# A change to a kernel

A Trainium2 kernel in raw Bass. Each change is traced through the code before it is run; then its result is given, and at the end why.

## The inputs

From the reference program:

~~~python
D_MODEL = 1024
BATCH = 1
SEQ = 256
DEPTH = 1
ML_HEADS = 4
ML_HEAD_DIM = 256
ML_W = ML_HEADS * ML_HEAD_DIM
ML_CHUNK = 64
SC_W = D_MODEL
CONV_K = 3
SB_HEADS = 16
SB_HEAD_DIM = 64
SB_W = SB_HEADS * SB_HEAD_DIM
SB_BLOCK = 128
N_BRANCH = 3
D_FF = 4 * D_MODEL
EPS = 1e-6
SPLIT_SIZES = (ML_W, ML_W, ML_W, ML_W, ML_HEADS, ML_HEADS,
               SC_W, SC_W, SC_W,
               SB_W, SB_W, SB_W,
               D_MODEL, D_MODEL, D_MODEL)
N_IN = sum(SPLIT_SIZES)
LRU_WIDTH = D_MODEL // 4
LRU_BLOCKS = 4
LRU_BLOCK_W = LRU_WIDTH // LRU_BLOCKS
LRU_CONV = 4
LRU_C = 8.0
GLA_HEADS = 4
GLA_DV = (D_MODEL // 4) // GLA_HEADS
GLA_DK = GLA_DV // 2
GLA_GATE_RANK = 16
GLA_TAU = 16.0
GLA_CHUNK = 64
MOBA_HEADS = 8
MOBA_DH = (D_MODEL // 2) // MOBA_HEADS
MOBA_BLOCK = 256
MOBA_TOPK = 3
MOBA_Q_CHUNK = 128
REL_BUCKETS = 32
REL_MAX_DIST = 128
D_FF_2 = -(-8 * D_MODEL // (3 * 256)) * 256
GLA_QK_W = GLA_HEADS * GLA_DK
GLA_V_W = GLA_HEADS * GLA_DV
RMS_EPS = 1e-6
def setup_inputs(seed=0):
    out = dict(first_inputs(seed))
    for name, value in second_inputs(seed + 1).items():
        if name != "x":
            out[name + "_2"] = value
    return out
def setup_inputs(seed=0):
    import zlib
    import numpy as np
    out = dict(_drawn_inputs(seed))
    spreads = {}
    factors = {'ml_norm_g': 4.042,
     'post_mix_norm_2': 3.472,
     'pre_ffn_norm_2': 3.398,
     'post_ffn_norm_2': 17.692,
     'lru_conv_b_2': 2.773,
     'lru_ba_2': 64.0,
     'lru_bx_2': 58.444,
     'gla_gate_b_2': 8.0,
     'gla_norm_2': 5.184,
     'rel_bias_2': 2.998}
    for name, (base, spread) in spreads.items():
        noise = np.random.default_rng([zlib.crc32(name.encode()), seed]).standard_normal(out[name].shape)
        drawn = base * np.exp(spread * noise) if base else spread * noise
        out[name] = __import__('jax').numpy.asarray(drawn.astype(out[name].dtype))
    for name, factor in factors.items():
        out[name] = (out[name] * factor).astype(out[name].dtype)
    return out
~~~

## The kernel

This version passes the check below. Parts that the changes do not touch are left out, as marked.

~~~python
from contextlib import ExitStack
import concourse.bass as bass
import concourse.mybir as mybir
F32 = mybir.dt.float32
F32R = mybir.dt.float32r
ALU = mybir.AluOpType
ACT = mybir.ActivationFunctionType
AX = mybir.AxisListType
P = 128
T = 256
TT = T // P
D = 1024
KD = D // P
NG = 512
UK = 4
EPS = 1e-6
MASKED = -1e30
ML_H, ML_D = 4, 256
SB_H, SB_D = 16, 64
CONV_K = 3
D_FF = 4 * D
# ... lines 22 to 41 left out
BUCKETS = 32
ROOT_FLOOR = 2.0 ** -100
GELU_C = 2.0 * (2.0 / 3.141592653589793) ** 0.5
# ... lines 45 to 51 stand in the diff
        ("gla_norm_2", 2)]
V_AT = {}
V_ROWS = 0
# ... lines 55 to 60 stand in the diff
        for j in range(2):
            g.append((f"{name}{j}", weight, [(col + j * NG, NG)], k, act, form))
    halves("sbq", "w_in", C_SBQ, "xT", "feat")
    halves("sbk", "w_in", C_SBK, "xT", "feat")
    halves("sbv", "w_in", C_SBV, "xT", "tok")
# ... lines 66 to 93 left out
GROUPS = plan_groups()
G_AT = {grp[0]: n for n, grp in enumerate(GROUPS)}
UNITS = [(n, k, min(UK, grp[3] - k)) for n, grp in enumerate(GROUPS) for k in range(0, grp[3], UK)]
# ... lines 97 to 118 left out
TURNS = [("x", KD, "norm_mix_g"), ("yml", KD, "ml_norm_g"), ("merged", KD, None),
# ... lines 120 to 133 left out
def build(nc, dram, out):
    ctx = ExitStack()
    def sb(name, shape, dt=F32, stack=None, side="left"):
        return (stack or ctx).enter_context(nc.sbuf_tensor(name, shape, dt, side=side))
    def sem(name):
        return ctx.enter_context(nc.semaphore(name))
    whi = sb("whi", [P, PARTS, UK, NG], F32R)
    wlo = sb("wlo", [P, PARTS, UK, NG], F32R)
    xT = sb("xT", [P, KD, 2, T], F32R)
    xT_hi, xT_lo = xT[:, :, 0, :], xT[:, :, 1, :]
    LC = LRU_W // P
# ... lines 145 to 154 stand in the diff
    root = sb("root", [P, 4], side="right")
    minus_rstd = sb("minus_rstd", [P, TT], side="right")
    row_sq = sb("row_sq", [P, T], side="right")
    factor3 = sb("factor3", [P, TT], side="right")
    mhalf = sb("mhalf", [P, 1], side="right")
    sel_r = sb("sel_r", [SPLIT_AT + ML_H, ML_H * P], F32R, side="right")
    m_parts = sb("m_parts", [SPLIT_AT + ML_H, T], F32R, side="right")
    up_scale = sb("up_scale", [P, TT], side="right")
# ... lines 163 to 169 stand in the diff
    mlkT = sb("mlkT", [P, KD, T], stack=area)
    area.close()
    ymlT_hi = sb("ymlT_hi", [P, KD, T], F32R, stack=mix)
    ymlT_lo = sb("ymlT_lo", [P, KD, T], F32R, stack=mix)
    ysbT_hi = sb("ysbT_hi", [P, KD, T], F32R, stack=mix)
    ysbT_lo = sb("ysbT_lo", [P, KD, T], F32R, stack=mix)
# ... lines 176 to 203 left out
    sbv = sb("sbv", [P, TT, D], stack=area)
    area.close()
    cT = sb("cT", [P, KD, T], stack=mix)
    zT = sb("zT", [P, KD, T + CONV_K - 1], stack=mix)
    conv = sb("conv", [P, 4, T], stack=mix)
    sb("pad0", [P, KD * T - KD * (CONV_K - 1) - 4 * T], stack=mix)
# ... lines 210 to 216 stand in the diff
    ml_sq = sb("ml_sq", [P, TT, ML_H], stack=mix)
    ml_ms = sb("ml_ms", [P, TT, ML_H], stack=mix)
    ml_rstd = sb("ml_rstd", [P, TT, ML_H], stack=mix)
    mix.close()
# ... lines 221 to 266 left out
    acc = ctx.enter_context(nc.psum_tensor("acc", [P, 2, 2, NG], F32))
    spare = ctx.enter_context(nc.psum_tensor("m", [P, 4, NG], F32))
    M = [spare[:, i, :] for i in range(4)]
    def banks(name):
# ... lines 271 to 279 stand in the diff
    read_act, read_dve = sem("read_act"), sem("read_dve")
    turned, turn_hi, turn_lo = sem("turned"), sem("turn_hi"), sem("turn_lo")
    tile_done = sem("tile_done")
    mean_ready, root_ready = sem("mean_ready"), sem("root_ready")
    sq_act, rstd_ready, factor_ready = sem("sq_act"), sem("rstd_ready"), sem("factor_ready")
    diag_ready, row_made, row_ready = sem("diag_ready"), sem("row_made"), sem("row_ready")
    bank_squared = sem("bank_squared")
# ... lines 287 to 294 stand in the diff
        sem(n) for n in ("rows_ready", "e_ready", "scans_ready"))
    cols_turned, c_ready, floor_ready = sem("cols_turned"), sem("c_ready"), sem("floor_ready")
    sums_ready, sb_hi, sb_lo = sem("sums_ready"), sem("sb_hi"), sem("sb_lo")
    sb_z, sb_log, sb_t, sb_tm, sb_r, sb_a, sb_am, sb_av, sb_y = (
        sem(n) for n in ("sb_z", "sb_log", "sb_t", "sb_tm", "sb_r", "sb_a", "sb_am", "sb_av", "sb_y"))
    sb_y_hi = sem("sb_y_hi")
    ml_s, ml_w, ml_wm, ml_p, ml_num, ml_y, ml_ss, ml_rs, yml_ready = (
        sem(n) for n in ("ml_s", "ml_w", "ml_wm", "ml_p", "ml_num", "ml_y", "ml_ss", "ml_rs", "yml_ready"))
    ysc_hi, ysc_lo = sem("ysc_hi"), sem("ysc_lo")
    a_hi, a_lo = sem("a_hi"), sem("a_lo")
    mb_exp, mb_inv_ready, mb_y_hi = sem("mb_exp"), sem("mb_inv_ready"), sem("mb_y_hi")
    mb_s, mb_logit, mb_max_ready, mb_e, mb_pt, mb_p, mb_av, mb_y = (
        sem(n) for n in ("mb_s", "mb_logit", "mb_max_ready", "mb_e", "mb_pt", "mb_p", "mb_av", "mb_y"))
    g_sets, glr_turned, glr_ready, g_gate, g_ln, g_min, g_cum, g_exp, g_qk, g_at, g_atc, g_atm = (
        sem(n) for n in ("g_sets", "glr_turned", "glr_ready", "g_gate", "g_ln", "g_min", "g_cum", "g_exp",
                         "g_qk", "g_at", "g_atc", "g_atm"))
    kl_turned, kl_ready, g_kv, g_state, g_o, g_osq, g_oss, g_rs, g_y, g_sig = (
        sem(n) for n in ("kl_turned", "kl_ready", "g_kv", "g_state", "g_o", "g_osq", "g_oss", "g_rs", "g_y",
                         "g_sig"))
    l_conv, l_gates, l_sig, l_exp, l_m2, l_mult, l_y, l_hi, l_lo, l_gin, l_gel, l_lam, l_sp, l_spn = (
        sem(n) for n in ("l_conv", "l_gates", "l_sig", "l_exp", "l_m2", "l_mult", "l_y", "l_hi", "l_lo",
                         "l_gin", "l_gel", "l_lam", "l_sp", "l_spn"))
    rest_out, up_squared, up_scaled, dn_scaled = (
        sem(n) for n in ("rest_out", "up_squared", "up_scaled", "dn_scaled"))
    gate2_ready, sig2_ready, act2_ready = sem("gate2_ready"), sem("sig2_ready"), sem("act2_ready")
    act2_hi, act2_lo = sem("act2_hi"), sem("act2_lo")
    weights = {n: dram[n] for n in dram}
    by_distance = nc.dram_tensor("by_distance", (1, MB_H * 2 * T), F32, kind="Internal").ap()
    by_query = nc.dram_tensor("by_query", (P, MB_H * 2 * T), F32, kind="Internal").ap()
    def land_count(u):
        return 16 * sum(len(GROUPS[UNITS[v][0]][2]) for v in range(u % LANDS, u + 1, LANDS))
# ... lines 326 to 338 stand in the diff
            if u >= LANDS:
                sp.wait_ge(lo_ready, u - LANDS + 1)
            at = 0
            if u == 0:
                (col, w), = segs
                for half, sem_of in enumerate((half_in, landed[0])):
# ... lines 345 to 352 stand in the diff
                sp.dma_start(land[:, u % LANDS, 0:m, at:at + w],
                             src[k * P:(k + m) * P, col:col + w].rearrange("(k p) n -> p k n", p=P)
                             ).then_inc(landed[u % LANDS], 16)
                at += w
# ... lines 357 to 366 stand in the diff
            if u == 5:
                sp.wait_ge(tab_ready, 1)
                sp.dma_start(by_distance.rearrange("a (h j) -> (a h) j", h=MB_H), tab[:]).then_inc(tab_out, 16)
            if u == SB0:
                sp.wait_ge(tab_out, 16)
                sp.dma_start(by_query, by_distance.to_broadcast([P, MB_H * 2 * T])).then_inc(copies_out, 16)
            if u == FIRST_U["up1"]:
                sp.wait_ge(turn_lo, TURN_AT["merged"] + 4)
                sp.wait_ge(turn_hi, TURN_AT["merged"] + 4)
                sp.dma_start(gain_a[:], dram["norm_final_g"].to_broadcast([P, D])).then_inc(gain_in, 16)
            if u == B2 + 4:
                sp.wait_ge(factor_ready, 1)
                sp.dma_start(gw2[:], dram["gla_gate_w2_2"]).then_inc(late_in, 16)
                for i, name in enumerate(("lru_wa_2", "lru_wx_2")):
                    for c in range(LC):
                        sp.dma_start(wab[:, i, c, :], dram[name][2 * c:2 * c + 2].rearrange("b i j -> (b i) j")
                                     ).then_inc(late_in, 16)
            if u == B2 + 5:
                sp.dma_start(gain_b[:], dram["post_mix_norm_2"].to_broadcast([P, D])).then_inc(gain_in, 16)
            if u == B2 + 9:
                sp.wait_ge(copies_out, 16)
# ... lines 388 to 393 left out
            if u == FIRST_U["dn0"]:
                sp.wait_ge(gained, 4)
                sp.dma_start(gain_b[:], dram["post_ffn_norm_2"].to_broadcast([P, D])).then_inc(gain_in, 16)
        for t in range(TT):
            for i, (c0, c1) in enumerate(STORES):
                sp.wait_ge(x_part, TT * len(PIECES) + len(STORES) * t + i + 1)
                sp.dma_start(out[t * P:(t + 1) * P, c0:c1], x_tok[:, t, c0:c1]).then_inc(stored, 16)
        sp.wait_ge(stored, 16 * TT * len(STORES))
    LATE = 16 * (1 + 2 * LC)
    @block.tensor
    def _(pe):
        mm = nc.tensor.matmul
# ... lines 406 to 434 left out
        def product(u, between):
            n, k0, m = UNITS[u]
            name, _, _, kk, act, form = GROUPS[n]
# ... lines 438 to 445 left out
            for k in range(m):
                if k == 0:
                    pe.wait_ge(lo_ready, u + 1)
# ... lines 449 to 451 left out
                if k % 2 == 0:
                    wait_operand(name, act, k0 + k + 2)
# ... lines 454 to 460 left out
                else:
                    for c in range(w // P):
                        to = acc[:, n % 2, c // 2, (c % 2) * T:(c % 2 + 1) * T]
                        cs = slice(c * P, (c + 1) * P)
                        mm(to, whi[:, s, k, cs], xh[:, k0 + k, :], start=first and c % 2 == 0, stop=False,
                           skip_group_check=True)
                        mm(to, whi[:, s, k, cs], xl[:, k0 + k, :], start=False, stop=False,
                           skip_group_check=True)
                        last = mm(to, wlo[:, s, k, cs], xh[:, k0 + k, :], start=False, stop=end,
                                  skip_group_check=True)
            last.then_inc(units_done, 1)
        def group_read(n):
            for eng, seen in (("act", read_act), ("dve", read_dve)):
                if eng in readers(GROUPS[n][0]):
                    pe.wait_ge(seen, reads_before(n, eng))
        def whole_product(u, between):
            n, k0, m = UNITS[u]
            name, _, _, kk, act, _ = GROUPS[n]
            s, to = u % PARTS, banks(name)
            if k0 == 0:
                group_read(n - 2)
# ... lines 482 to 485 left out
            if k0 == 0 and name in ("up0", "gu1"):
                older = n % 2
# ... lines 488 to 494 stand in the diff
                    wait_operand(name, act, k0 + k + 1)
# ... lines 496 to 506 stand in the diff
            def over(k, weight, moving, opens=False, ends=False):
                for c in range(NG // P):
                    to = acc[:, 0, c // 2, (c % 2) * T:(c % 2 + 1) * T]
                    last = mm(to, weight[:, s, k, c * P:(c + 1) * P], moving[:, k0 + k, :],
                              start=opens and c % 2 == 0, stop=ends, skip_group_check=True)
                return last
            for b in range(UK // 2):
                if b == 0:
                    pe.wait_ge(half_hi, u + 1)
                else:
                    pe.wait_ge(hi_ready, u + 1)
                pe.wait_ge(turn_hi, k0 // 2 + b + 1)
                for k in (2 * b, 2 * b + 1):
                    over(k, whi, xT_hi, opens=k0 + k == 0)
                pe.wait_ge(turn_lo, k0 // 2 + b + 1)
                for k in (2 * b, 2 * b + 1):
                    over(k, whi, xT_lo)
                if u == 0 and b == 0:
# ... lines 525 to 532 stand in the diff
            last.then_inc(units_done, 1)
        def tile_product(u, t):
            n, k0, m = UNITS[u]
            name, _, _, kk, act, _ = GROUPS[n]
            xh, xl = lhs_of(act)
            s, ts, to = u % PARTS, slice(t * P, (t + 1) * P), acc[:, n % 2, t, :]
            pe.wait_ge(hi_ready, u + 1)
            pe.wait_ge(lo_ready, u + 1)
            for k in range(m):
                end = k0 + k == kk - 1
                wait_operand(name, act, k0 + k + 1)
# ... lines 544 to 547 left out
        def turn_tiles():
            for t in range(TT):
                for b in range(2):
# ... lines 551 to 555 left out
                    last.then_inc(turned, 1)
# ... lines 557 to 561 left out
        def first_gated(u, between):
            n, k0, m = UNITS[u]
# ... lines 564 to 583 left out
            for k in range(m):
                if k == 0 and first_unit:
                    pe.wait_ge(half_lo, 2)
                elif k == (m // 2 if first_unit else 0):
                    pe.wait_ge(lo_ready, u + 1)
                last = over(k, wlo, xT_hi, ends=k0 + k == KD - 1)
            last.then_inc(units_done, 1)
        def turn(stage, src, col0=0, bank=0, half=None):
            _, kk, _ = [s for s in TURNS if s[0] == stage][0]
            if TURN_AT[stage]:
                pe.wait_ge(turn_lo, TURN_AT[stage])
            for b in range(kk // 2) if half is None else (2 * half, 2 * half + 1):
                for i in range(2):
                    for t in range(TT):
                        k = 2 * b + i
                        last = nc.tensor.transpose(M[bank + b][:, (i * TT + t) * P:(i * TT + t + 1) * P],
                                                   src[:, t, col0 + k * P:col0 + (k + 1) * P], ident)
                last.then_inc(turned, 1)
# ... lines 602 to 607 left out
        def sb_scores(h):
            if h == 0:
                pe.wait_ge(read_dve, reads_before(G_AT["sbv1"], "dve"))
                pe.wait_ge(tab_ready, 1)
# ... lines 612 to 621 left out
            for i in range(2):
                hs = slice(SB_D * i, SB_D * (i + 1))
                mm(M[(h + i) % 4][:, T:T + P], sbkT[hs, c, P:T], sbqT[hs, c, P:T], start=False, stop=True,
                   skip_group_check=True).then_inc(sb_z, 1)
# ... lines 626 to 658 left out
        def ml_scores(h):
# ... lines 660 to 666 left out
            for i in range(2):
                c = 2 * h + i
                mm(s[:, 0:T], mlkT[:, c, 0:P], mlqT[:, c, :], start=i == 0, stop=i == 1, skip_group_check=True)
                mm(s[:, T:T + P], mlkT[:, c, P:T], mlqT[:, c, P:T], start=False, stop=i == 1,
                   skip_group_check=True)
# ... lines 672 to 705 left out
        def mb_values(p):
# ... lines 707 to 712 left out
            for i in range(2):
                vs = slice((2 * p + i) * MB_D, (2 * p + i + 1) * MB_D)
                mm(to[MB_D * i:MB_D * (i + 1), 0:T], mbv[:, 0, vs], mbp[:, p % 2, i, 0:T], start=True, stop=False,
                   skip_group_check=True)
# ... lines 717 to 727 left out
        def gla_gate():
            pe.wait_ge(late_in, LATE)
# ... lines 730 to 751 left out
        def gla_values():
            pe.wait_ge(g_state, 1)
            pe.wait_ge(g_atm, 1)
            for t in range(TT):
# ... lines 756 to 761 left out
                for h in range(GLA_H):
                    hs = slice(h * GLA_DV, (h + 1) * GLA_DV)
                    last = mm(to[:, hs], gattn[:, h, t, :], gv[:, t, hs], start=False, stop=True,
                              skip_group_check=True)
            last.then_inc(g_o, 1)
        def lru_gates():
            pe.wait_ge(l_conv, 1)
            pe.wait_ge(late_in, LATE)
            pe.wait_ge(row_ready, 2)
            for i in range(2):
                for c in range(LC):
                    for b in range(2):
                        bs = slice(64 * b, 64 * b + 64)
                        last = mm(M[2 * i + b][bs, c * T:(c + 1) * T], wab[bs, i, c, :], lw[bs, 0, c, :],
                                  start=True, stop=True)
# ... lines 777 to 793 stand in the diff
                turn("merged", tok, half=0)
            if (u, k) == (FIRST_U["out0"], 2):
                pe.wait_ge(read_dve, reads_before(G_AT["psc1"], "dve"))
                turn("merged", tok, half=1)
            if (u, k) == (LAST_U["out1"], 2):
                pe.wait_ge(read_dve, reads_before(G_AT["out0"], "dve"))
                turn("h2", x_tok, half=0)
            if (u, k) == (FIRST_U["up0"], 2):
                pe.wait_ge(read_dve, reads_before(G_AT["out1"], "dve"))
                turn("h2", x_tok, half=1)
            if (u, k) == (LAST_U["down1"], 2):
                pe.wait_ge(xg_ready, 1)
                turn("h3", tok, half=0)
# ... lines 807 to 813 stand in the diff
                spread(1, "h3")
            if (u, k) == (FIRST_U["gu0"], 2):
                pe.wait_ge(x_part, TT * len(PIECES))
                turn("h4", x_tok, half=1)
# ... lines 818 to 856 left out
        for u in range(NU):
# ... lines 858 to 867 left out
            elif whole(name):
                whole_product(u, between)
            elif name == "gu0":
                first_gated(u, between)
            elif u < 2:
                first_product(u)
# ... lines 874 to 880 stand in the diff
            if u == U_IF:
                if_gates()
            if u == U_IF + 6:
# ... lines 884 to 907 left out
    def _(act):
        steps = [0]
        squares_done = [0]
        activate = nc.scalar.activation
        def link(ins):
            steps[0] += 1
            ins.then_inc(act_step, 1)
            act.wait_ge(act_step, steps[0])
        def split(u):
# ... lines 917 to 923 left out
            activate(whi[:, u % PARTS, 0:m, 0:w], land[:, u % LANDS, 0:m, 0:w], ACT.Copy).then_inc(hi_ready, 1)
        def square(j, src, junk, halves):
            for t in range(TT):
                cols = slice(halves[0] * NG, (halves[-1] + 1) * NG)
                ins = activate(junk, src[:, t, cols], ACT.Square, scale=D ** -0.5,
                               accum_out=squares[:, j, halves[0], t:t + 1])
# ... lines 930 to 932 left out
            ins.then_inc(sq_act, 1)
            act.wait_ge(sq_act, squares_done[0])
        def turn_split(stage, hi, k_to=0, bank=0, half=None, only=None):
            _, kk, gain = [s for s in TURNS if s[0] == stage][0]
            more = 2 if stage == "h4" else 0
            for b in only or (range(kk // 2) if half is None else (2 * half, 2 * half + 1)):
                act.wait_ge(turned, TURN_AT[stage] + b + 1 + more)
                if gain is None:
                    last = activate(hi[:, k_to + 2 * b:k_to + 2 * b + 2, :],
                                    M[bank + b][:, :].rearrange("p (k t) -> p k t", k=2), ACT.Copy)
                else:
                    for i in range(2):
                        g = V_AT[gain] + 2 * b + i
                        last = activate(hi[:, k_to + 2 * b + i, :], M[bank + b][:, i * T:(i + 1) * T], ACT.Copy,
                                        scale=vecs[:, g:g + 1])
                last.then_inc(turn_hi, 1)
        def tile_splits():
            g = V_AT["pre_ffn_norm_2"]
            for t in range(TT):
                for b in range(2):
                    act.wait_ge(turned, TURN_AT["h4"] + 2 * t + b + 1)
# ... lines 954 to 960 left out
        def tile_square(name, t):
# ... lines 962 to 968 left out
            activate(tok[:, t, half * NG:(half + 1) * NG], acc[:, G_AT[name] % 2, t, :], ACT.Square,
                     scale=D ** -0.5 if j == 4 else dn_scale[:, t:t + 1],
                     accum_out=squares[:, j, half, t:t + 1]).then_inc(bank_squared, 1)
# ... lines 972 to 989 left out
        def sb_leading(h):
# ... lines 991 to 993 left out
            activate(sbw_hi[:, h % 2], sbw[:, h % 2], ACT.Copy).then_inc(sb_hi, 1)
# ... lines 995 to 999 left out
        def sb_result(h):
            act.wait_ge(sb_av, h // 2 + 1)
            activate(ysbT_hi[:, h // 2, :], M[h % 4][:, 0:T], ACT.Copy).then_inc(sb_y_hi, 1)
# ... lines 1003 to 1008 left out
        def ml_squares(h):
            act.wait_ge(ml_y, h + 1)
            for t in range(TT):
                last = activate(sbw[:, t, 0:T], mlo[:, t, h * ML_D:(h + 1) * ML_D], ACT.Square,
                                accum_out=ml_sq[:, t, h:h + 1])
            last.then_inc(ml_ss, 1)
            act.wait_ge(ml_ss, h + 1)
        def mb_exps(p):
            act.wait_ge(mb_max_ready, p + 1)
            for i in range(2):
                s, h = mbs[:, p % 2, i], 2 * p + i
                activate(s[:, 0:P], s[:, 0:P], ACT.Exp, bias=mb_max[:, h, 0:1], accum_out=mb_sum[:, h, 0:1])
                last = activate(s[:, P:3 * P], s[:, P:3 * P], ACT.Exp, bias=mb_max[:, h, 1:2],
                                accum_out=mb_sum[:, h, 1:2])
# ... lines 1023 to 1030 left out
        def mb_weights(p):
# ... lines 1032 to 1034 left out
            activate(mbp[:, p % 2], spare[:, 2:4, 0:3 * P], ACT.Copy).then_inc(mb_p, 1)
        def mb_leading(p):
            act.wait_ge(mb_av, p + 1)
            activate(y2T_hi[:, LC + 2 + p, :], M[(2, 2, 0, 1)[p]][:, 0:T], ACT.Copy).then_inc(mb_y_hi, 1)
# ... lines 1039 to 1044 left out
        def gla_exps():
            act.wait_ge(g_cum, 1)
            activate(gla[:, 3], gla[:, 1], ACT.Exp).then_inc(g_exp, 1)
            activate(gla[:, 4], gla[:, 1], ACT.Exp, scale=-1.0).then_inc(g_exp, 1)
# ... lines 1049 to 1056 left out
        def gla_squares():
            act.wait_ge(g_o, 1)
            activate(gsq.rearrange("p a b -> p (a b)"), M[3][:, :], ACT.Square).then_inc(g_osq, 1)
        def lru_log():
            lam = vecs[:, V_AT["lru_lambda_2"]:V_AT["lru_lambda_2"] + LC]
            link(activate(lamb[:, 0], lam, ACT.Abs))
            activate(lamb[:, 1], lamb[:, 0], ACT.Exp, scale=-1.0).then_inc(l_lam, 1)
# ... lines 1064 to 1072 left out
        def lru_gelu():
            act.wait_ge(l_gin, 1)
            activate(lw[:, 8], lw[:, 6], ACT.Sigmoid, scale=GELU_C).then_inc(l_gel, 1)
# ... lines 1076 to 1086 left out
        def lru_result():
            act.wait_ge(l_y, 1)
            activate(y2T_hi[:, 0:LC, :], lw[:, 7], ACT.Copy).then_inc(l_hi, 1)
        def up_leading(name):
            j = int(name[2:])
            act.wait_ge(up_squared, j + 1)
            activate(aT_hi[:, 4 * j:4 * j + 4, :].rearrange("p a b -> p (a b)"), relu2[:, j % 2, :],
                     ACT.Copy).then_inc(a_hi, 1)
        def gu_leading(name):
# ... lines 1096 to 1116 stand in the diff
            ends = u == LAST_U[name]
            if u == FIRST_U["out0"]:
                turn_split("merged", ysbT_hi, half=1)
            if u == FIRST_U["up0"]:
                turn_split("h2", xT_hi, half=1)
                square(1, x_tok, tok[:, 0, 0:NG], (1,))
# ... lines 1123 to 1141 left out
            before = GROUPS[UNITS[u - 1][0]][0]
            if u > 0 and u - 1 == LAST_U[before] and before[:2] == "up":
                up_leading(before)
# ... lines 1145 to 1151 stand in the diff
                last.then_inc(if_hi, 1)
            if u == 1:
                act.wait_ge(tab_done, 1)
                activate(tab[:, :], M[1][0:MB_H, :], ACT.Copy).then_inc(tab_ready, 1)
            if u == LAST_U["psc1"]:
                turn_split("merged", ysbT_hi, half=0)
# ... lines 1158 to 1172 left out
            if u == U_IF + 6:
                act.wait_ge(cols_turned, 1)
                act.wait_ge(c_ready, 1)
                activate(floor_col[:].rearrange("p t h -> p (t h)"), M[2][:, TT * ML_H:2 * TT * ML_H], ACT.Exp,
                         scale=-1.0).then_inc(floor_ready, 1)
            i = u - SB0
            if i == 0:
                act.wait_ge(tab_out, 16)
                act.wait_ge(ones_in, 16)
                activate(sums_r[:, :], con[:, K_TRI:K_TRI + 2 * P], ACT.Copy).then_inc(sums_ready, 1)
# ... lines 1183 to 1185 left out
            if u - 1 in (LAST_U["mlo0"], LAST_U["mlo1"]):
# ... lines 1187 to 1189 left out
                for t in range(TT):
                    last = activate(mlo[:, t, j * NG:(j + 1) * NG], acc[:, G_AT[f"mlo{j}"] % 2, t], ACT.Exp,
                                    scale=minus_rstd[:, t:t + 1])
# ... lines 1193 to 1212 left out
            if ends and name[:3] == "scb":
                j = int(name[3])
                act.wait_ge(read_dve, reads_before(n, "dve"))
                activate(yscT_hi[:, 4 * j:4 * j + 4, :], conv[:], ACT.Copy).then_inc(ysc_hi, 1)
            if ends and name[:2] == "up":
                j = int(name[2:])
                product_done(name)
                activate(relu[:, j % 2, :].rearrange("p (a b) -> p a b", b=T), banks(name)[:, :, T:],
                         ACT.Copy).then_inc(rest_out, 1)
# ... lines 1222 to 1282 left out
            if ends and name[:2] == "gu":
# ... lines 1284 to 1287 left out
                if whole(name):
                    activate(gu2[:, j % 2], banks(name)[:, :, T:], ACT.Copy).then_inc(rest_out, 1)
                else:
                    activate(up2[:, j % 2], acc[:, n % 2, 1, :].rearrange("p (a b) -> p a b", b=T),
                             ACT.Copy).then_inc(rest_out, 1)
                act.wait_ge(gate2_ready, j + 1)
                activate(sig2[:, j % 2], act2[:, j % 2], ACT.Sigmoid).then_inc(sig2_ready, 1)
    @block.vector
    def _(dve):
        v = nc.vector
        steps = [0]
        def link(ins):
            steps[0] += 1
            ins.then_inc(dve_step, 1)
            dve.wait_ge(dve_step, steps[0])
        def split(u):
# ... lines 1304 to 1309 left out
            v.tensor_tensor(wlo[:, u % PARTS, 0:m, 0:w], land[:, u % LANDS, 0:m, 0:w],
                            whi[:, u % PARTS, 0:m, 0:w].bitcast(F32), ALU.subtract).then_inc(lo_ready, 1)
        def half_split(u, half):
# ... lines 1313 to 1315 left out
            v.tensor_tensor(wlo[:, u % PARTS, ks, :], land[:, u % LANDS, ks, :], whi[:, u % PARTS, ks, :].bitcast(F32),
                            ALU.subtract).then_inc((half_lo, lo_ready)[half], 1)
        def make_diag(i, stage):
            if stage == 3:
                dve.wait_ge(factor_ready, 1)
            else:
                dve.wait_ge(rstd_ready, stage if stage == 5 else stage + 1)
            f = factor3 if stage == 3 else rstd[:, stage, :]
            for t in range(TT):
                last = v.tensor_scalar(diag[:, t, :], ident, f[:, t:t + 1], None, ALU.mult)
            last.then_inc(diag_ready, 1)
# ... lines 1327 to 1331 left out
        def turn_split(stage, hi, lo, k_to=0, bank=0, half=None, only=None):
            _, kk, gain = [s for s in TURNS if s[0] == stage][0]
            more = 2 if stage == "h4" else 0
            for b in only or (range(kk // 2) if half is None else (2 * half, 2 * half + 1)):
                dve.wait_ge(turn_hi, TURN_AT[stage] + b + 1 + more)
                ks = slice(k_to + 2 * b, k_to + 2 * b + 2)
                if gain is None:
                    last = v.tensor_tensor(lo[:, ks, :], M[bank + b][:, :].rearrange("p (k t) -> p k t", k=2),
                                           hi[:, ks, :].bitcast(F32), ALU.subtract)
                else:
                    for i in range(2):
                        g, k = V_AT[gain] + 2 * b + i, k_to + 2 * b + i
                        last = v.scalar_tensor_tensor(out=lo[:, k, :], in0=M[bank + b][:, i * T:(i + 1) * T],
                                                      scalar=vecs[:, g:g + 1], in1=hi[:, k, :].bitcast(F32),
                                                      op0=ALU.mult, op1=ALU.subtract)
                last.then_inc(turn_lo, 1)
# ... lines 1348 to 1554 left out
        def tile_gain(name, t):
            dve.wait_ge(bank_squared, ORDER.index((name, t)) + 1)
            dve.wait_ge(gain_in, 32 if name[:3] == "mix" else 48)
            half = int(name[-1])
            cols = slice(half * NG, (half + 1) * NG)
# ... lines 1560 to 1571 left out
        def tile_inverse(j, t):
            i = t if j == 4 else TT + t
            dve.wait_ge(root_ready, i + 1)
            link(v.reciprocal(rstd[:, j, t:t + 1], root[:, i:i + 1]))
        def residual(j, t, pieces):
            dve.wait_ge(gained, ORDER.index(("mix1" if j == 4 else "dn1", t)) + 1)
# ... lines 1578 to 1587 stand in the diff
        dve.wait_ge(half_hi, 1)
        v.tensor_tensor(wlo[:, 0, 0:UK // 2, :], land[:, 0, 0:UK // 2, :], whi[:, 0, 0:UK // 2, :].bitcast(F32),
                        ALU.subtract).then_inc(half_lo, 1)
        turn_split("x", xT_hi, xT_lo, only=(1,))
        dve.wait_ge(hi_ready, 1)
        dve.wait_ge(landed[0], land_count(0))
        v.tensor_tensor(wlo[:, 0, UK // 2:, :], land[:, 0, UK // 2:, :], whi[:, 0, UK // 2:, :].bitcast(F32),
# ... lines 1595 to 1601 stand in the diff
            ends = u == LAST_U[name]
            flat = acc[:, n % 2].rearrange("p a b -> p (a b)")
            if u == FIRST_U["out0"]:
                turn_split("merged", ysbT_hi, ysbT_lo, half=1)
            if u == FIRST_U["up0"]:
                turn_split("h2", xT_hi, xT_lo, half=1)
# ... lines 1608 to 1632 left out
            elif u not in (B2 + 13, B2 + 14, LAST_U["mix1"]):
                split(u + 2)
            if u == 0:
                dve.wait_ge(if_hi, 1)
                for i in range(2):
# ... lines 1638 to 1643 stand in the diff
                turn_split("h2", xT_hi, xT_lo, half=0)
            if u == LAST_U["down1"]:
                turn_split("h3", xT_hi, xT_lo, half=0)
# ... lines 1647 to 1658 left out
            if u == U_IF + 1:
# ... lines 1660 to 1672 left out
                v.tensor_scalar(f_row[:, :], f_row[:, :], b_if[:, 1:2], None, ALU.add).then_inc(rows_ready, 1)
# ... lines 1674 to 1753 left out
            if ends and name[:3] in ("psb", "pml", "psc"):
# ... lines 1755 to 1758 left out
                if name[:3] == "psb":
                    v.tensor_tensor(m, acc[:, n % 2], gate[:], ALU.mult).then_inc(read_dve, 1)
# ... lines 1761 to 1783 left out
            if ends and name[:4] == "down":
                dve.wait_ge(read_dve, reads_before(n, "dve"))
                dve.wait_ge(gain_in, 16)
                cols = slice(j * NG, (j + 1) * NG)
                v.tensor_tensor(tok[:, :, cols], x_tok[:, :, cols],
                                gain_a[:, cols].unsqueeze(1).to_broadcast([P, TT, NG]), ALU.mult).then_inc(xg_ready, 1)
            if ends and name[:2] == "up":
# ... lines 1791 to 1793 left out
                dve.wait_ge(rest_out, j + 1)
# ... lines 1795 to 1883 left out
            if ends and name[:2] == "gu":
# ... lines 1885 to 1889 left out
                dve.wait_ge(rest_out, D_FF // NG + j + 1)
                if whole(name):
                    link(v.tensor_tensor(a, banks(name)[:, 0:2, 0:T], a, ALU.add))
                    v.tensor_tensor(a, a, along(2), ALU.mult).then_inc(gate2_ready, 1)
                    v.tensor_tensor(b, banks(name)[:, 2:4, 0:T], b, ALU.add).then_inc(read_dve, 1)
                else:
                    if j >= 2:
                        dve.wait_ge(act2_hi, j - 1)
                    v.tensor_tensor(a, acc[:, n % 2, 0, :].rearrange("p (a b) -> p a b", b=T), along(2),
                                    ALU.mult).then_inc(gate2_ready, 1)
# ... lines 1900 to 1908 left out
    def _(pool):
        g = nc.gpsimd
        steps = [0]
        def link(ins):
            steps[0] += 1
            ins.then_inc(pool_step, 1)
            pool.wait_ge(pool_step, steps[0])
# ... lines 1916 to 1933 left out
        signal(g.memset(ymlT_hi[:, 0:2, :].bitcast(F32), 1.0), heat_set)
        link(g.memset(mhalf[:], -0.5))
        signal(g.memset(rel33[BUCKETS:BUCKETS + 1, :], 1.0), pool_set)
        inverse_root(0, [(sq_act, 1)])
# ... lines 1938 to 1944 stand in the diff
        link(g.tensor_copy(m_parts[0:ML_H, :], negm_row[:, :]))
        signal(g.tensor_tensor(m_parts[SPLIT_AT:SPLIT_AT + ML_H, :], negm_row[:, :],
                               m_parts[0:ML_H, :].bitcast(F32), ALU.subtract), m_split)
# ... lines 1948 to 1966 left out
        pool.wait_ge(sq_act, 7)
# ... lines 1968 to 1979 left out
        link(g.affine_select(out=gattn[:], in_=gattn[:], pattern=[[0, GLA_H], [0, TT], [1, P]],
                             compare_op=ALU.is_ge, fill=0.0, base=0, channel_multiplier=-1))
# ... lines 1982 to 1989 left out
INPUTS = ["x", "norm_mix_g", "w_in", "b_if", "ml_norm_g", "conv_w", "w_ml_proj", "w_sc_proj", "w_sb_proj",
          "w_out", "norm_mlp_g", "w_up", "w_down", "norm_final_g", "pre_mix_norm_2", "post_mix_norm_2",
          "pre_ffn_norm_2", "post_ffn_norm_2", "w_in_2", "w_out_2", "lru_conv_w_2", "lru_conv_b_2",
          "lru_wa_2", "lru_ba_2", "lru_wx_2", "lru_bx_2", "lru_lambda_2", "gla_gate_w2_2", "gla_gate_b_2",
          "gla_norm_2", "rel_bias_2", "w_ffn_gate_2", "w_ffn_up_2", "w_ffn_down_2"]
# ... lines 1995 to 2001 stand in the diff
    hot = np.zeros((BUCKETS + 1, 2 * T), np.float32)
    exact = BUCKETS // 2
# ... lines 2004 to 2011 left out
    return {"con": con, "sel": sel, "hot": hot}
def kernel(**inputs):
    import numpy as np
    import concourse.bacc as bacc
    from concourse.bass_utils import run_bass_kernel_spmd
# ... lines 2017 to 2030 stand in the diff
        arrays[name] = np.ascontiguousarray(a)
    arrays.update(constants())
    dram = {name: nc.dram_tensor("in_" + name, a.shape, F32, kind="ExternalInput").ap() for name, a in arrays.items()}
    out = nc.dram_tensor("out", (T, D), F32, kind="ExternalOutput").ap()
    build(nc, dram, out)
    r = run_bass_kernel_spmd(nc, [{"in_" + name: a for name, a in arrays.items()}], core_ids=[0])
    return r.results[0]["out"].reshape(1, T, D)
~~~

## The check

Each version is built for the chip and then run in the instruction-level simulator with its race detector on. The run must end, and the outputs must be finite and agree with the reference within bounds. A version can fail by a data race, a semaphore race, a deadlock, NaN or inf, wrong values, a read of memory that it has not written, or a refusal by the build. The simulator fills memory that was never written with NaN and refuses most reads of bytes that still belong to an earlier tile.

## Change 1, to the kernel above

~~~diff
--- before.py
+++ after.py
@@ -45,7 +45,7 @@
 PIECES = ((0, 2 * P), (2 * P, NG), (NG, D))
 STORES = ((0, NG), (NG, 3 * NG // 2), (3 * NG // 2, D))
 LANDS, PARTS = 3, 3
-K_ID, K_TRI, K_ONES, K_END = 0, P, 2 * P, 3 * P
+K_TRI, K_ONES, K_END = 0, P, 2 * P
 VECS = [("norm_mix_g", 8), ("norm_mlp_g", 8), ("pre_mix_norm_2", 8), ("pre_ffn_norm_2", 8),
         ("ml_norm_g", 8), ("conv_w", 24), ("lru_conv_w_2", 8), ("lru_conv_b_2", 2),
         ("lru_ba_2", 2), ("lru_bx_2", 2), ("lru_lambda_2", 2), ("gla_gate_b_2", 1),
@@ -55,6 +55,7 @@
 for _name, _rows in VECS:
     V_AT[_name] = V_ROWS
     V_ROWS += _rows
+L_ID, L_VEC, L_BIAS, L_END = 0, P, P + V_ROWS, P + V_ROWS + 2
 def plan_groups():
     g = []
     def halves(name, weight, col, act, form, k=KD):
@@ -145,10 +146,9 @@
     x_tok = sb("x_tok", [P, TT, D], side="right")
     tok = sb("tok", [P, TT, D], side="right")
     con = sb("con", [P, K_END], side="right")
+    lead = sb("lead", [P, L_END], side="right")
     diag = sb("diag", [P, TT, P], side="right")
-    rows = diag[:, 0, :]
     row = sb("row", [P, T], side="right")
-    vecs = sb("vecs", [P, V_ROWS], side="right")
     squares = sb("squares", [P, 7, 2, TT], side="right")
     mean_sq = sb("mean_sq", [P, 7, TT], side="right")
     rstd = sb("rstd", [P, 7, TT], side="right")
@@ -163,7 +163,9 @@
     dn_scale = sb("dn_scale", [P, TT], side="right")
     land = sb("land", [P, LANDS, UK, NG], side="right")
     lamb = sb("lamb", [P, 8, LC], side="right")
-    ident = con[:, K_ID:K_ID + P]
+    ident = lead[:, L_ID:L_ID + P]
+    vecs = lead[:, L_VEC:L_VEC + V_ROWS]
+    b_if = lead[0:ML_H, L_BIAS:L_BIAS + 2]
     negones = con[:, K_ONES:K_ONES + P]
     mix, area = ExitStack(), ExitStack()
     mlqT = sb("mlqT", [P, KD, T], stack=area)
@@ -210,7 +212,7 @@
     mlo = sb("mlo", [P, TT, D], stack=mix)
     sbw = sb("sbw", [P, 2, 3 * P], stack=mix)
     sba = sb("sba", [P, 2, 3 * P], stack=mix)
-    b_if = sb("b_if", [ML_H, 2], stack=mix)
+    sb("pad2", [P, 2], stack=mix)
     c_col = sb("c_col", [P, TT, ML_H], stack=mix)
     floor_col = sb("floor_col", [P, TT, ML_H], stack=mix)
     ml_den = sb("ml_den", [P, 4, TT], stack=mix)
@@ -271,9 +273,9 @@
         in_spare = int(name[2:]) % 2 == (1 if name[:2] == "up" else 0)
         return spare[:, :, :] if in_spare else acc[:].rearrange("p a b c -> p (a b) c")
     landed = [sem(f"landed{i}") for i in range(LANDS)]
-    x_in = [sem(f"x_in{half}") for half in range(2)]
-    rows_in, con_in, small_in, gain_in, late_in = (
-        sem(n) for n in ("rows_in", "con_in", "small_in", "gain_in", "late_in"))
+    x_in = [sem(f"x_in{t}") for t in range(TT)]
+    lead_in, small_in, gain_in, late_in = (
+        sem(n) for n in ("lead_in", "small_in", "gain_in", "late_in"))
     tab_out, copies_out, bias_in, stored = (sem(n) for n in ("tab_out", "copies_out", "bias_in", "stored"))
     half_hi, half_lo = sem("half_hi"), sem("half_lo")
     hi_ready, lo_ready, units_done = sem("hi_ready"), sem("lo_ready"), sem("units_done")
@@ -287,8 +289,7 @@
     xg_ready, gained, x_part = sem("xg_ready"), sem("gained"), sem("x_part")
     half_in, ones_in, heat_set, minus_ready = (sem(n) for n in ("half_in", "ones_in", "heat_set", "minus_ready"))
     act_step, dve_step, pool_step = sem("act_step"), sem("dve_step"), sem("pool_step")
-    vecs_turned, vecs_ready, tab_done, tab_ready = (
-        sem(n) for n in ("vecs_turned", "vecs_ready", "tab_done", "tab_ready"))
+    tab_done, tab_ready = sem("tab_done"), sem("tab_ready")
     pool_set, m_split = sem("pool_set"), sem("m_split")
     if_hi, if_lo, if_done = sem("if_hi"), sem("if_lo"), sem("if_done")
     rows_ready, e_ready, scans_ready = (
@@ -326,13 +327,10 @@
     block = ctx.enter_context(nc.Block())
     @block.sync
     def _(sp):
-        sp.dma_start(rows[0:V_ROWS, :], dram["vectors"]).then_inc(rows_in, 16)
-        sp.dma_start(con[:, 0:P], dram["con"][:, 0:P]).then_inc(con_in, 16)
-        def load_x(half):
-            cols = slice(half * NG, (half + 1) * NG)
-            for t in range(TT):
-                sp.dma_start(x_tok[:, t, cols], dram["x"][t * P:(t + 1) * P, cols]).then_inc(x_in[half], 16)
-        load_x(0)
+        for t in range(TT):
+            sp.dma_start(x_tok[:, t, :], dram["x"][t * P:(t + 1) * P, :]).then_inc(x_in[t], 16)
+            if t == 0:
+                sp.dma_start(lead[:, :], dram["lead"]).then_inc(lead_in, 16)
         def load(u):
             n, k, m = UNITS[u]
             _, weight, segs, *_ = GROUPS[n]
@@ -345,8 +343,6 @@
                     ks = slice(half * UK // 2, (half + 1) * UK // 2)
                     sp.dma_start(land[:, 0, ks, :], weights[weight][ks.start * P:ks.stop * P, col:col + w].rearrange(
                         "(k p) n -> p k n", p=P)).then_inc(sem_of, 16)
-                    if half == 0:
-                        load_x(1)
                 return
             for i, (col, w) in enumerate(segs):
                 src = weights[weight if isinstance(weight, str) else weight[i]]
@@ -357,10 +353,9 @@
         for u in range(NU):
             load(u)
             if u == 2:
-                sp.dma_start(con[:, P:], dram["con"][:, P:]).then_inc(ones_in, 16)
+                sp.dma_start(con[:, :], dram["con"]).then_inc(ones_in, 16)
                 sp.dma_start(w_if[:], dram["w_in"][:, C_IF:C_IF + 2 * ML_H].rearrange(
                     "(k p) n -> p k n", p=P)).then_inc(small_in, 16)
-                sp.dma_start(b_if[:], dram["b_if"]).then_inc(small_in, 16)
                 sp.dma_start(hot[:], dram["hot"]).then_inc(small_in, 16)
                 sp.dma_start(sel[:], dram["sel"]).then_inc(small_in, 16)
                 sp.dma_start(rel33[0:BUCKETS, :], dram["rel_bias_2"]).then_inc(small_in, 16)
@@ -488,7 +483,11 @@
                 pairs = ((2 * older, 2 * older + 1), (2 - 2 * older, 3 - 2 * older))
             for pair in pairs:
                 if pair is not pairs[0]:
-                    group_read(n - 1)
+                    if name == "gu1":
+                        pe.wait_ge(gate2_ready, 1)
+                        pe.wait_ge(rest_out, D_FF // NG + 1)
+                    else:
+                        group_read(n - 1)
                 for k in range(m):
                     if k > 0 and pair is pairs[-1]:
                         between(u, k)
@@ -496,11 +495,11 @@
                     for c in pair:
                         mm(to[:, c, :], whi[:, s, k, c * P:(c + 1) * P], xT[:, k0 + k].rearrange("p a t -> p (a t)"),
                            start=k0 + k == 0, stop=False, skip_group_check=True)
-            pe.wait_ge(lo_ready, u + 1)
-            for k in range(m):
-                for c in range(NG // P):
-                    last = mm(to[:, c, 0:T], wlo[:, s, k, c * P:(c + 1) * P], xT_hi[:, k0 + k, :], start=False,
-                              stop=k0 + k == kk - 1, skip_group_check=True)
+                pe.wait_ge(lo_ready, u + 1)
+                for k in range(m):
+                    for c in pair:
+                        last = mm(to[:, c, 0:T], wlo[:, s, k, c * P:(c + 1) * P], xT_hi[:, k0 + k, :], start=False,
+                                  stop=k0 + k == kk - 1, skip_group_check=True)
             last.then_inc(units_done, 1)
         def first_product(u):
             s, k0 = u % PARTS, UNITS[u][1]
@@ -525,8 +524,6 @@
                     pe.wait_ge(half_lo, 1)
                     for k in range(UK // 2):
                         over(k, wlo, xT_hi)
-                    pe.wait_ge(x_in[1], 16 * TT)
-                    turn("x", x_tok, half=1)
             pe.wait_ge(lo_ready, u + 1)
             for k in range(UK // 2 if u == 0 else 0, UK):
                 last = over(k, wlo, xT_hi, ends=k0 + k == KD - 1)
@@ -777,17 +774,22 @@
             last.then_inc(l_gates, 1)
         def warm(times):
             for _ in range(times):
-                mm(M[3][:, :], ymlT_hi[:, 0, 0:P], ymlT_hi[:, 0:2, :].rearrange("p a b -> p (a b)"), start=True,
+                mm(acc[:, 1, 1, :], ymlT_hi[:, 0, 0:P], ymlT_hi[:, 0:2, :].rearrange("p a b -> p (a b)"), start=True,
                    stop=True)
+        def first_turn():
+            for t in range(TT):
+                pe.wait_ge(x_in[t], 16)
+                for k in range(KD):
+                    last = nc.tensor.transpose(M[k // 2][:, (k % 2 * TT + t) * P:(k % 2 * TT + t + 1) * P],
+                                               x_tok[:, t, k * P:(k + 1) * P], ident)
+                    if t == TT - 1 and k % 2 == 1:
+                        last.then_inc(turned, 1)
+                if t == 0:
+                    warm(4)
         pe.wait_ge(heat_set, 1)
-        warm(9)
-        pe.wait_ge(con_in, 16)
-        pe.wait_ge(rows_in, 16)
-        nc.tensor.transpose(M[0][:, 0:V_ROWS], rows[0:V_ROWS, :], ident[0:V_ROWS, 0:V_ROWS]).then_inc(vecs_turned, 1)
-        warm(6)
-        pe.wait_ge(x_in[0], 16 * TT)
-        pe.wait_ge(vecs_ready, 1)
-        turn("x", x_tok, half=0)
+        warm(7)
+        pe.wait_ge(lead_in, 16)
+        first_turn()
         def between(u, k):
             if (u, k) == (LAST_U["psc1"], 2):
                 pe.wait_ge(read_dve, reads_before(G_AT["psc0"], "dve"))
@@ -807,7 +809,7 @@
             if (u, k) == (B2, 2):
                 pe.wait_ge(xg_ready, 2)
                 turn("h3", tok, half=1)
-            if (u, k) == (1, UK):
+            if (u, k) == (2, 2):
                 pe.wait_ge(ones_in, 16)
                 spread(0, "x")
             if (u, k) == (B2 + 1, 3):
@@ -874,7 +876,7 @@
             else:
                 product(u, between)
             if u == 1:
-                pe.wait_ge(small_in, 80)
+                pe.wait_ge(small_in, 64)
                 pe.wait_ge(pool_set, 1)
                 pe.wait_ge(turn_lo, KD // 2)
                 mm(M[1][0:MB_H, :], rel33[:, :], hot[:, :], start=True, stop=True).then_inc(tab_done, 1)
@@ -1096,21 +1098,16 @@
             j = int(name[2:])
             act.wait_ge(act2_ready, j + 1)
             activate(a2T_hi[:, 2 * j:2 * j + 2, :], act2[:, j % 2], ACT.Copy).then_inc(act2_hi, 1)
-        act.wait_ge(vecs_ready, 1)
-        turn_split("x", xT_hi, half=0)
+        act.wait_ge(heat_set, 1)
+        activate(tok[:, 0, 0:1], ymlT_hi[:, 0, 0:1].bitcast(F32), ACT.Square)
+        act.wait_ge(lead_in, 16)
+        turn_split("x", xT_hi, only=(0, 1, 2))
         act.wait_ge(landed[0], land_count(0))
         activate(whi[:, 0, UK // 2:, :], land[:, 0, UK // 2:, :], ACT.Copy).then_inc(hi_ready, 1)
-        turn_split("x", xT_hi, half=1)
+        turn_split("x", xT_hi, only=(3,))
         act.wait_ge(landed[1], land_count(1))
         activate(whi[:, 1, 0:UK // 2, :], land[:, 1, 0:UK // 2, :], ACT.Copy).then_inc(half_hi, 1)
         activate(whi[:, 1, UK // 2:, :], land[:, 1, UK // 2:, :], ACT.Copy).then_inc(hi_ready, 1)
-        for t in range(TT):
-            square_sum = activate(tok[:, 0, :], x_tok[:, t, :], ACT.Square, scale=D ** -0.5,
-                                  accum_out=squares[:, 0, 0, t:t + 1])
-            if t == 0:
-                link(square_sum)
-        squares_done[0] += 1
-        square_sum.then_inc(sq_act, 1)
         for u in range(NU):
             n = UNITS[u][0]
             name = GROUPS[n][0]
@@ -1145,7 +1142,15 @@
             if u > 0 and u - 1 == LAST_U[before] and before[:2] == "gu":
                 gu_leading(before)
             if u == 0:
-                act.wait_ge(small_in, 80)
+                for t in range(TT):
+                    act.wait_ge(x_in[t], 16)
+                    square_sum = activate(tok[:, 0, :], x_tok[:, t, :], ACT.Square, scale=D ** -0.5,
+                                          accum_out=squares[:, 0, 0, t:t + 1])
+                    if t == 0:
+                        link(square_sum)
+                squares_done[0] += 1
+                square_sum.then_inc(sq_act, 1)
+                act.wait_ge(small_in, 64)
                 for i in range(2):
                     last = activate(w_if_hi[:, :, i], w_if[:, :, i * ML_H:(i + 1) * ML_H].unsqueeze(2).to_broadcast(
                         [P, KD, 8, ML_H]), ACT.Copy)
@@ -1578,10 +1583,8 @@
             for c0, c1 in pieces:
                 v.scalar_tensor_tensor(out=x_tok[:, t, c0:c1], in0=mixed[:, t, c0:c1], scalar=rstd[:, j, t:t + 1],
                                        in1=x_tok[:, t, c0:c1], op0=ALU.mult, op1=ALU.add).then_inc(x_part, 1)
-        dve.wait_ge(vecs_turned, 1)
-        v.tensor_copy(vecs[:, :], M[0][:, 0:V_ROWS]).then_inc(vecs_ready, 1)
         link(v.memset(one_row[:, :], 1.0))
-        dve.wait_ge(vecs_ready, 1)
+        dve.wait_ge(lead_in, 16)
         dve.wait_ge(half_in, 16)
         v.tensor_copy(whi[:, 0, 0:UK // 2, :], land[:, 0, 0:UK // 2, :]).then_inc(half_hi, 1)
         turn_split("x", xT_hi, xT_lo, only=(0,))
@@ -1595,7 +1598,6 @@
                         ALU.subtract).then_inc(lo_ready, 1)
         turn_split("x", xT_hi, xT_lo, half=1)
         split(1)
-        make_diag(0, 0)
         for u in range(NU):
             n = UNITS[u][0]
             name = GROUPS[n][0]
@@ -1638,6 +1640,8 @@
                     last = v.tensor_tensor(w_if_lo[:, :, i], w_if[:, :, i * ML_H:(i + 1) * ML_H].unsqueeze(2).to_broadcast(
                         [P, KD, 8, ML_H]), w_if_hi[:, :, i].bitcast(F32), ALU.subtract)
                 last.then_inc(if_lo, 1)
+            if u == 0:
+                make_diag(0, 0)
             if u == LAST_U["psc1"]:
                 turn_split("merged", ysbT_hi, ysbT_lo, half=0)
             if u == LAST_U["out1"]:
@@ -1938,7 +1942,7 @@
         signal(g.tensor_scalar(minus_rstd[:, :], rstd[:, 0, :], -1.0, None, ALU.mult), minus_ready)
         link(g.memset(sel_r[:].bitcast(F32), 0.0))
         link(g.memset(m_parts[:].bitcast(F32), 0.0))
-        pool.wait_ge(small_in, 80)
+        pool.wait_ge(small_in, 64)
         for at in (0, SPLIT_AT):
             link(g.tensor_copy(sel_r[at:at + ML_H, :], sel[:, :]))
         pool.wait_ge(scans_ready, 1)
@@ -1995,7 +1999,6 @@
 def constants():
     import numpy as np
     con = np.zeros((P, K_END), np.float32)
-    con[:, K_ID:K_ID + P] = np.eye(P)
     con[:, K_TRI:K_TRI + P] = -np.tril(np.ones((P, P)))
     con[:, K_ONES:K_ONES + P] = -1.0
     sel = np.repeat(np.eye(ML_H), P, axis=1).astype(np.float32)
@@ -2017,14 +2020,16 @@
     nc = bacc.Bacc("TRN2", target_bir_lowering=False, num_devices=1, dynamic_dma_scratch_size=1024)
     vector_rows = dict(VECS)
     arrays = {}
-    arrays["vectors"] = np.concatenate([np.asarray(inputs[name]).reshape(n, P) for name, n in VECS])
+    lead = np.zeros((P, L_END), np.float32)
+    lead[:, L_ID:L_ID + P] = np.eye(P)
+    lead[:, L_VEC:L_VEC + V_ROWS] = np.concatenate([np.asarray(inputs[name]).reshape(n, P) for name, n in VECS]).T
+    lead[0:ML_H, L_BIAS:L_BIAS + 2] = np.asarray(inputs["b_if"]).reshape(2, ML_H).T
+    arrays["lead"] = lead
     for name in INPUTS:
-        if name in vector_rows:
+        if name in vector_rows or name == "b_if":
             continue
         a = np.asarray(inputs[name])
-        if name == "b_if":
-            a = a.reshape(2, ML_H).T
-        elif name == "lru_wa_2" or name == "lru_wx_2":
+        if name == "lru_wa_2" or name == "lru_wx_2":
             a = a.reshape(a.shape[1:])
         elif name != "rel_bias_2":
             a = a.reshape(-1, a.shape[-1])
~~~

### Trace

1. Hunks in order.
- Constants: `K_ID` goes; `L_ID, L_VEC, L_BIAS, L_END` arrive.
- SBUF: `lead` holds identity, `vecs` and `b_if`; `rows` and `vecs` go; `pad2` takes the old `b_if` place in `mix`.
- Semaphores: `x_in` per row tile, `lead_in`; `rows_in`, `con_in`, `vecs_turned`, `vecs_ready` go.
- Sync queue: x in two full-row loads, `lead` between them, `con` whole under `ones_in`, no `b_if` load.
- `whole_product`: new waits for gu1, and `wlo` products moved inside the pair loop.
- PE start: `warm` targets `acc[:, 1, 1, :]`; `first_turn` replaces two half turns; `spread(0, "x")` moves to (2, 2); `small_in` 80 becomes 64.
- ACT: a one-column Square into `tok[:, 0, 0:1]`, new turn order, x squares moved to u == 0.
- DVE: vecs copy removed, `make_diag(0, 0)` moved into u == 0. Pool: 64. Host: `lead` built.

2. Widths of `lead`. VECS adds to 32 + 8 + 24 + 8 + 2 + 2 + 2 + 2 + 1 + 2 = 83, so `L_END` = 213 floats, 852 bytes. Removed: 512 bytes of `con` and 332 of `vecs`, so growth is 8 bytes; no total can be formed. `.T` of [83, 128] is [128, 83], what the PE transpose used to produce. `b_if` becomes [2, 4].T in partitions 0..3. The loop skips VECS names and `b_if`, and nothing printed asks for `dram["vectors"]` any longer.

3. Does every reader of `lead` follow its DMA? PE waits `lead_in` before `first_turn`, ACT before its first `turn_split`, DVE before its first `scalar_tensor_tensor`. Each wait is for the full 16, and one DMA feeds the semaphore. Pool, if it reads any of it, does so behind products of those engines. `small_in` now has w_if, hot, sel and rel33: 4 x 16 = 64, matching all three printed waits. `con` has one DMA on `ones_in`, waited by `spread` and by the sums copy.

4. `first_turn`: t = 0 writes columns 0:128 and 256:384 of M[0..3]; t = 1 writes the other columns. The increment comes at t = 1, k = 1, 3, 5, 7, so bank k // 2 is finished when `turned` reaches k // 2 + 1. ACT waits `TURN_AT + b + 1` per bank, so PE is not writing the bank read. The total stays 4. `warm(4)` between the tiles goes to an `acc` bank that no engine reads until group 1, whose first product opens with start. No bank conflict appears.

5. Could the opening deadlock? ACT does turns 0, 1, 2, then `hi_ready`, then turn 3. DVE's turn 0 needs `turn_hi` 1, then half_lo, turn 1, `hi_ready` 1, turns 2 and 3. PE has all four turned before unit 0, which needs only `turn_hi`/`turn_lo` up to 2. Nothing waits backwards.

6. The moved norm. ACT at u == 0 raises `sq_act`, Pool computes rstd, ACT then raises `if_hi` after `small_in` 64. DVE at u == 0 passes `if_hi`, raises `if_lo`, then `make_diag`. PE needs the diagonal at (2, 2). The small loads are issued after load(2), which needs no `lo_ready`. DVE's split(2) precedes this block, so unit 2 can open. The `tab` product into M[1] is issued before the spread in the old order and in the new, so the move does not newly set the spread against ACT's read of M[1]. The spread's own lines are left out.

7. gu1's weaker wait. older = n % 2, so the second pair is gu0's two banks. DVE reads bank 0 in the instruction that raises `gate2_ready`; ACT copies bank 1 into `up2` and raises `rest_out`, the ninth increment after eight ups: 8 + 1. Both banks are covered by reading instructions. Lines 1900 to 1908 are left out; a read there of `acc` would be needless after the copy.

8. `wlo` inside the pair: for up0 the first pair waits `lo_ready` u + 1, raised by DVE's split two iterations earlier, before the half-1 turn of h2. Each c has its own bank and its opening start comes before its lo products, so accumulation is unchanged.

9. The new ACT instruction: `activate(tok[:, 0, 0:1], ymlT_hi[:, 0, 0:1].bitcast(F32), ACT.Square)`. Its input is written, since `heat_set` is waited. Its output has no increment. At u == 0, `activate(tok[:, 0, :], x_tok[:, t, :], ...)` writes the same column. Is anything between them ordering the two writes? `turned`, `landed[...]` and `x_in[t]` depend on PE transposes and DMAs, none of which awaits an ACT instruction. The `link` on t == 0 follows the first overlapping write, and `small_in` comes after both.

10. Does a same-engine overlap count? The kernel's only printed use for that `link` is ordering two ACT writes of `tok[:, 0, :]`; their accumulator columns differ. The Trainium skill calls ACT's queue strict FIFO, and says of VectorE that program order without a semaphore did not protect a read-after-write; issue order is thus not completion. Later increments (`turn_hi`, `hi_ready`) could carry the order back only through a wait ACT makes before u == 0. Lines 917 to 923 and 1123 to 1141 are left out; the printed waits carry none. The overlap stays open.

11. Weighing. Data placement, counts, banks and progress all close. What remains is the unlinked one-column write of `tok` against the first x square, present on every schedule if the detector treats same-engine writes as unordered, which the existing `link` suggests. The forecast is a data race on `tok[:, 0, 0:1]`, with doubt, because in-order ACT completion would make it harmless.

Verdict before the run: it fails with a data race (chance of passing: 50 in 100).

### Result

The version failed with a semaphore race.

~~~text
SemaphoreRace: Activation (I-6424) increments semaphore 113:half_hi from 1 to 2 and is not ordered after PE (I-458)'s wait for it >= 1, which can be met by DVE (I-7538) (incremented it to 1) and also by this update: on hardware the wait may pass after either.
~~~

## Trying a fix

PE's wait is `pe.wait_ge(half_hi, u + 1)` at u = 0. It counts DVE's increment on unit 0's first half; Activation's increment to 2 belongs to unit 1. Before the change, ACT's `turn_split("x", xT_hi, half=1)` waited on transposes that PE issued inside `first_product`, after that wait. `first_turn` now raises `turned` to 4 before unit 0, so ACT needs only transposes and DMAs and may increment first. Its increment must follow DVE's, or PE's wait. A wait by ACT on `half_hi` for 1, before its own increment, supplies this without delaying the transposes. A related slip is step 9's unlinked write of `tok[:, 0, 0:1]`, which also lacks an ordering with a later ACT instruction; `link` closes it.

~~~diff
--- before.py
+++ after.py
@@ -1100,5 +1100,5 @@
             activate(a2T_hi[:, 2 * j:2 * j + 2, :], act2[:, j % 2], ACT.Copy).then_inc(act2_hi, 1)
         act.wait_ge(heat_set, 1)
-        activate(tok[:, 0, 0:1], ymlT_hi[:, 0, 0:1].bitcast(F32), ACT.Square)
+        link(activate(tok[:, 0, 0:1], ymlT_hi[:, 0, 0:1].bitcast(F32), ACT.Square))
         act.wait_ge(lead_in, 16)
         turn_split("x", xT_hi, only=(0, 1, 2))
@@ -1107,4 +1107,5 @@
         turn_split("x", xT_hi, only=(3,))
         act.wait_ge(landed[1], land_count(1))
+        act.wait_ge(half_hi, 1)
         activate(whi[:, 1, 0:UK // 2, :], land[:, 1, 0:UK // 2, :], ACT.Copy).then_inc(half_hi, 1)
         activate(whi[:, 1, UK // 2:, :], land[:, 1, UK // 2:, :], ACT.Copy).then_inc(hi_ready, 1)
~~~

ACT's increment to 2 now follows DVE's to 1, the one PE's wait counts. DVE reaches that increment after `lead_in` and `half_in` alone, so ACT's wait closes no cycle. The `link` uses `act_step`, whose count grows with it, and orders the two writes of `tok`. The risk left is a second fault that the first one hid, most likely around the spread moved to (2, 2) or gu1's narrower wait, both resting on left-out lines. Chance of passing: 77 in 100.

The patched version passed the check.

The run confirms that the two edits together pass; the patched version was not run on a chip. The wait cures the fault, giving up ACT's freedom to copy unit 1's first half before DVE's first copy. A wait by ACT for `half_lo` 1 would serve too. The `link` is not proven alone. ACT's "only transposes and DMAs" omits Pool's `heat_set`, and DVE's "alone" omits its linked `one_row` memset. The left-out-line risks are guesses.

## Why change 1 failed

The deciding rule concerns a wait for at least a count. An increment that the wait did not count is safe when it is ordered after the wait, or after the increments that the wait counted; ordered after neither, it races if the wait can also be met by it in place of a counted one. The message states the first half, and the patch uses the second.

Before the change, the half turn that PE issued inside `first_product` held ACT back past PE's wait. No line said that it did so.

By the code a chip could be harmed, since nothing makes DVE's copy precede ACT's increment and PE could read `whi` too early. ACT's increment comes only after four turn splits and unit 1's load, but neither waits for DVE's copy; this is inferred from the printed lines, not run.

The trace in hindsight. Step 5 stopped short. Its deadlock walk ("Nothing waits backwards") holds, but it never asked which increments can meet PE's `half_hi` wait. Step 11 then went wrong in saying that counts close, as the count on `half_hi` did not. Listing the two printed `.then_inc` lines on `half_hi` and following ACT's waits back to `first_turn` would have shown that the removed `turn("x", x_tok, half=1)` carried the order. Step 5 even noted that PE has all four turns done before unit 0, which is the lost edge.

Steps 9 and 10 raised the `tok[:, 0, 0:1]` overlap, and step 11 forecast it as the failure. The message does not report it. The patched version links that write, so no run shows whether the check objects to it unlinked.

Step 6's claim that the `tab` product came before the spread in the old order too is an inference, as the call that ran the spread at `(1, UK)` is not printed. The widths in step 2 recount correctly.

To carry over. When work is moved ahead of a wait, list every increment of the semaphore that wait reads. For each one that the wait does not count, check that it is still ordered after the wait or after the increments the wait counts; the moved work may have been what carried that order.
